# A change to a kernel

A Trainium2 kernel in Tile. Each change is traced through the code before it is run; then its result is given, and at the end why.

## The inputs

From the reference program:

~~~python
D_MODEL = 1024
BATCH = 1
SEQ = 1024
DEPTH = 2
CTX_LEN = 256
GRID_W = 64
N_EVEN = (DEPTH + 1) // 2
N_ODD = DEPTH // 2
RMS_EPS = 1e-6
NEG_INF = -1e30
MOD_INIT = 0.5
SSD_HEADS = 16
SSD_HEAD_DIM = 64
SSD_INNER = SSD_HEADS * SSD_HEAD_DIM
SSD_GROUPS = 2
SSD_STATE = 128
SSD_CONV_W = 3
SSD_CHUNK = 128
DT_MIN = 0.001
DT_MAX = 0.1
SSD_GN = SSD_GROUPS * SSD_STATE
NA_HEADS = 16
NA_HEAD_DIM = 64
NA_INNER = NA_HEADS * NA_HEAD_DIM
NA_WIN_R = 8
NA_WIN_C = 16
NA_QBLOCK = 16
NA_KCOLS = 2 * NA_WIN_C
SC_INNER = D_MODEL
SC_CONV_W = 3
D_FF = 4 * D_MODEL
OFF_X = 0
OFF_B = OFF_X + SSD_INNER
OFF_DT = OFF_B + SSD_GN
OFF_K = OFF_DT + 2 * SSD_HEADS
OFF_V = OFF_K + NA_INNER
OFF_C = OFF_V + NA_INNER
OFF_Z = OFF_C + SSD_GN
OFF_Q = OFF_Z + SSD_INNER
IN0_COLS = OFF_Q + NA_INNER
CONV0_CH = SSD_INNER + 2 * SSD_GN
kernel_name = "hybrid_ssd_natten_shortconv_dit"
~~~

The reference program's inputs, by name, type and shape:

~~~text
x: float32 [1, 1024, 1024]
c: float32 [1, 1024]
ctx: float32 [1, 256, 1024]
c_ctx: float32 [1024]
mod_w: float32 [2, 1024, 6144]
mod_b: float32 [2, 6144]
norm_mix_w: float32 [2, 1024]
norm_mlp_w: float32 [2, 1024]
mlp_w1: float32 [2, 1024, 4096]
mlp_w2: float32 [2, 4096, 1024]
ssdna_in_w: float32 [1, 1024, 5664]
ssdna_conv_w: float32 [1, 3, 1536]
ssdna_conv_b: float32 [1, 1536]
ssd_dt_bias: float32 [1, 2, 16]
ssd_a_log: float32 [1, 2, 16]
ssd_d: float32 [1, 16]
ssd_norm_w: float32 [1, 1024]
na_rpb: float32 [1, 16, 15, 31]
ssdna_out_w: float32 [1, 2048, 1024]
sc_in_w: float32 [1, 1024, 3072]
sc_conv_w: float32 [1, 3, 1024]
sc_out_w: float32 [1, 1024, 1024]
final_norm_w: float32 [1024]
~~~

## The kernel

This version passes the check below. Parts that the changes do not touch are left out, as marked.

~~~python
from contextlib import ExitStack
import numpy as np
import concourse.bass as bass
import concourse.tile as tile
from concourse import mybir
F32 = mybir.dt.float32
F32R = mybir.dt.float32r
AF = mybir.ActivationFunctionType
OP = mybir.AluOpType
PSUM = bass.MemoryType.PSUM
DRAM = bass.MemoryType.DRAM
D = 1024
S = 1024
NCTX = 256
T = S + NCTX
EPS = 1e-6
BIG = 1e30
NCH = 10
_VEC = {}
_n = 0
for _name, _w in (("c", 8), ("cctx", 8), ("modb", 96), ("nmix", 16), ("nmlp", 16), ("nfin", 8),
                  ("nssd", 8), ("dskip", 8), ("cw0", 12), ("cw1", 12), ("cw2", 12), ("cb", 12),
# ... lines 23 to 25 left out
NVEC = _n
OFF_B, OFF_DT, OFF_K = 1024, 1280, 1312
OFF_V, OFF_C, OFF_Z, OFF_Q = 2336, 3360, 3616, 4640
IN_BLOCKS = ([i * 128 for i in range(10)] + [OFF_C, OFF_C + 128, OFF_DT]
             + [OFF_Z + i * 128 for i in range(8)] + [OFF_Q + i * 128 for i in range(8)]
             + [OFF_K + i * 128 for i in range(8)] + [OFF_V + i * 128 for i in range(8)])
BLK_X, BLK_B, BLK_C, BLK_DT, BLK_Z, BLK_Q, BLK_K, BLK_V = 0, 8, 10, 12, 13, 21, 29, 37
def body(nc, tc, a, out, dump=None):
    ctx = ExitStack()
    sbuf = lambda name, bufs=1, stack=None: (stack or ctx).enter_context(
        tc.tile_pool(name=name, bufs=bufs, reuse_waits="tile"))
    psum = lambda name, bufs, stack: stack.enter_context(
        tc.tile_pool(name=name, bufs=bufs, space=PSUM, reuse_waits="tile"))
    cp = sbuf("consts")
    dp = ctx.enter_context(tc.tile_pool(name="scratch", bufs=1, space=DRAM))
    vec = cp.tile([128, NVEC], F32, name="vec")
    nc.sync.dma_start(vec, a["vecs"])
    rows = cp.tile([128, 64], F32, name="rows")
    tri = cp.tile([128, 2, 128], F32, name="tri")
    ident = cp.tile([128, 128], F32, name="ident")
    ones = cp.tile([128, 128], F32, name="ones")
    nc.vector.memset(ones, 1.0)
    neghalf = cp.tile([128, 4], F32, name="neghalf")
    nc.vector.memset(neghalf, -0.5)
    V = lambda name, i: vec[:, _VEC[name][0] + i:_VEC[name][0] + i + 1]
    VS = lambda name: vec[:, _VEC[name][0]:_VEC[name][1]]
    modv = cp.tile([128, 96], F32, name="modv")
    MV = lambda l, i, k: modv[:, l * 48 + i * 8 + k:l * 48 + i * 8 + k + 1]
    MVS = lambda l, i: modv[:, l * 48 + i * 8:l * 48 + i * 8 + 8]
    s1v = cp.tile([128, 48], F32, name="s1v")
    modc = cp.tile([128, 16], F32, name="modc")
    sc = cp.tile([128, 2, 8], F32, name="sc")
    def split(hi, lo, src):
        nc.scalar.copy(hi, src)
        nc.vector.tensor_sub(lo, src, hi.bitcast(F32))
    class Weights:
        def __init__(self, pool, srcs, wf, wh):
            self.pool, self.srcs, self.wf, self.wh = pool, srcs, wf, wh
            self.ready, self.n = [], 0
        def prefetch(self, n):
            while len(self.ready) < n and self.n < len(self.srcs):
                wf = self.pool.tile([128, 4, 128], F32, name="wf", bufs=self.wf)
                nc.sync.dma_start(wf, self.srcs[self.n])
                h = self.pool.tile([128, 4, 128], F32R, name="wh", bufs=self.wh)
                l = self.pool.tile([128, 4, 128], F32R, name="wl", bufs=self.wh)
                split(h, l, wf)
                self.ready.append((h, l))
                self.n += 1
        def take(self, n):
            self.prefetch(n)
            got, self.ready = self.ready[:n], self.ready[n:]
            return got
    halves = lambda src, kb: [src[:, i * 4:i * 4 + 4] for i in range(kb // 4)]
    def gemm(ps, ws, xs):
        n = len(xs)
        for k in range(n):
            wh, wl = ws[k // 4]
            wh, wl = wh[:, k % 4], wl[:, k % 4]
            xh, xl = xs[k]
            nc.tensor.matmul(ps, wh, xh, start=k == 0, stop=False)
            nc.tensor.matmul(ps, wh, xl, start=False, stop=False)
            nc.tensor.matmul(ps, wl, xh, start=False, stop=k == n - 1)
    def rstd_bcast(pool, alloc, acc, n):
        nt = n // 128
        p1 = alloc()
        for t in range(nt):
            nc.tensor.matmul(p1[:, t:t + 1], acc[:, t * 128:t * 128 + 128], ones[:, 0:1], start=True, stop=True)
        ms = pool.tile([128, 4], F32, name="ms", bufs=2)
        nc.vector.tensor_scalar(ms[:, :nt], p1[:, :nt], 1.0 / D, EPS, op0=OP.mult, op1=OP.add)
        r = pool.tile([128, 4], F32, name="rs", bufs=2)
        nc.gpsimd.tensor_tensor(r[:, :nt], ms[:, :nt], neghalf[:, :nt], op=OP.pow)
        t1 = pool.tile([128, 4], F32, name="nt", bufs=2)
        nc.vector.tensor_mul(t1[:, :nt], r[:, :nt], r[:, :nt])
        nc.vector.tensor_mul(t1[:, :nt], t1[:, :nt], ms[:, :nt])
        nc.vector.tensor_scalar(t1[:, :nt], t1[:, :nt], -0.5, 1.5, op0=OP.mult, op1=OP.add)
        nc.vector.tensor_mul(r[:, :nt], r[:, :nt], t1[:, :nt])
        pb = alloc()
        for t in range(nt):
            dg = pool.tile([128, 128], F32, name="dg", bufs=2)
            nc.vector.tensor_scalar(dg, ident, r[:, t:t + 1], None, op0=OP.mult)
            nc.tensor.matmul(pb[:, t * 128:t * 128 + 128], ones, dg, start=True, stop=True)
        return pb
    def sumsq(pool, acc, k, src, n):
        if k == 0:
            nc.scalar.activation(acc, src, AF.Square)
        else:
            sq = pool.tile([128, 512], F32, name="xr", bufs=3)
            nc.scalar.activation(sq[:, :n], src, AF.Square)
            nc.vector.tensor_add(acc, acc, sq[:, :n])
    def norm_apply(pool, src, pb, s1, sh, hi, lo, n):
        xr = pool.tile([128, 512], F32, name="xr", bufs=3)
        nc.vector.tensor_mul(xr[:, :n], src, pb[:, :n])
        nc.scalar.activation(xr[:, :n], xr[:, :n], AF.Identity, bias=sh, scale=s1)
        split(hi, lo, xr[:, :n])
    def mod_cols(pool, alloc, l, c0, w=256):
        mw = pool.tile([128, 8, w], F32, name="mw", bufs=1)
        nc.sync.dma_start(mw, a["mod_w"][l].rearrange("(k p) c -> p k c", p=128)[:, :, c0:c0 + w])
        acc = pool.tile([128, w], F32, name="macc", bufs=1)
        nc.vector.tensor_scalar(acc, mw[:, 0], sc[:, 0, 0:1], None, op0=OP.mult)
        for k in range(1, 8):
            nc.vector.scalar_tensor_tensor(acc, mw[:, k], sc[:, 0, k:k + 1], acc, op0=OP.mult, op1=OP.add)
        p = alloc()
        n = w // 128
        for b in range(n):
            nc.tensor.matmul(p[:, b:b + 1], acc[:, b * 128:b * 128 + 128], ones[:, 0:1], start=True, stop=True)
        o = l * 48 + c0 // 128
        nc.vector.tensor_add(modv[:, o:o + n], p[:, :n], VS("modb")[:, o:o + n])
    def scale1(dst, scale, w):
        nc.vector.scalar_tensor_tensor(dst, scale, 1.0, w, op0=OP.add, op1=OP.mult)
    th_ = cp.tile([128, 2, 8], F32, name="th0")
    cc = vec[:, 0:16].rearrange("p (s k) -> p s k", s=2)
    nc.scalar.activation(th_, cc, AF.Tanh, scale=0.5)
    nc.vector.scalar_tensor_tensor(sc, th_, 1.0, cc, op0=OP.add, op1=OP.mult)
    nc.vector.tensor_scalar(sc, sc, 0.5, None, op0=OP.mult)
    hconv = cp.tile([128, 48], F32, name="hconv")
    nc.vector.tensor_scalar(hconv, vec[:, _VEC["cw0"][0]:_VEC["cb"][1]], 0.5, None, op0=OP.mult)
    L0 = ExitStack()
    blocks = [(BLK_DT, 3), (BLK_B, 3), (BLK_B + 1, 3), (BLK_C, 2), (BLK_C + 1, 2)]
# ... lines 144 to 146 left out
    W = Weights(sbuf("w0", 1, L0), [h for b, _ in blocks for h in halves(a["in_w"][b], 8)], 2, 3)
    blocks = iter(blocks)
    hp = sbuf("h0", 1, L0)
    hh = [hp.tile([128, T], F32R, name=f"hh{k}") for k in range(8)]
    hl = [hp.tile([128, T], F32R, name=f"hl{k}") for k in range(8)]
    pst = ExitStack()
    pp = psum("ps", 1, pst)
    G = lambda: pp.tile([128, 512], F32, name="g", tag="g", bufs=4)
    R = lambda shape=(128, 512): pp.tile(list(shape), F32, name="r", tag="r", bufs=4)
    with ExitStack() as st:
        sp = sbuf("start", 1, st)
        xt = [sp.tile([128, 8, 512], F32, name=f"x{t}") for t in range(2)]
        xc = sp.tile([128, 8, 256], F32, name="xc")
        xin = a["xT"].rearrange("(k p) s -> p k s", p=128)
        mwin = a["mod_w"][0].rearrange("(k p) (i c) -> p k i c", p=128, c=1024)
        mws = []
        def load_mod(k):
            mw = sp.tile([128, 8, 2, 128], F32, name="mw0", bufs=4)
            for i in range(2):
                nc.sync.dma_start(mw[:, :, i], mwin[:, :, i, k * 128:k * 128 + 128])
            mws.append(mw)
        nc.sync.dma_start(xt[0], xin[:, :, 0:512])
        nc.sync.dma_start(ident, a["ident"])
        load_mod(0)
        nc.sync.dma_start(xt[1], xin[:, :, 512:1024])
        load_mod(1)
        nc.sync.dma_start(xc, a["ctxT"].rearrange("(k p) s -> p k s", p=128))
        for k in range(2, 8):
            load_mod(k)
        nc.sync.dma_start(rows, a["rows"])
        nc.sync.dma_start(tri, a["tri"])
        segs = [(xt[0], 0, 512), (xt[1], 512, 512), (xc, 1024, 256)]
        rbs = []
        for x, o, n in segs:
            acc = sp.tile([128, 512], F32, name="acc", bufs=2)
            for k in range(8):
                sumsq(sp, acc[:, :n], k, x[:, k], n)
            pb = rstd_bcast(sp, R, acc, n)
            rb = sp.tile([128, 512], F32, name="rb", bufs=3)
            nc.scalar.copy(rb[:, :n], pb[:, :n])
            rbs.append(rb)
        mb = VS("modb")
        for k in range(8):
            p = R()
            for i in range(2):
                for kk in range(8):
                    nc.tensor.matmul(p[:, i * 2:i * 2 + 2], mws[k][:, kk, i], sc[:, :, kk], start=kk == 0, stop=kk == 7)
            pv = p[:, 0:4].rearrange("p (i s) -> p s i", s=2)
            mk = mb[:, k:16:8]
            nc.vector.tensor_add(modv[:, k:16:8], pv[:, 0], mk)
            nc.vector.tensor_add(modc[:, k:16:8], pv[:, 1], mk)
            scale1(s1v[:, k:k + 1], MV(0, 1, k), V("nmix", k))
            scale1(s1v[:, 8 + k:9 + k], modc[:, 8 + k:9 + k], V("nmix", k))
            for (x, o, n), rb in zip(segs, rbs):
                if o < 1024:
                    s1, sh = s1v[:, k:k + 1], MV(0, 0, k)
                else:
                    s1, sh = s1v[:, 8 + k:9 + k], modc[:, k:k + 1]
                norm_apply(sp, x[:, k], rb, s1, sh, hh[k][:, o:o + n], hl[k][:, o:o + n], n)
    SEG = ((0, 512), (512, 512), (1024, 256))
    perm = lambda t, i: t[:, 0:1024].rearrange("p (r b c) -> p b r c", r=16, b=8)[:, 4 * i:4 * i + 4]
    def in_block(b, permuted=False):
        blk, nseg = next(blocks)
        assert blk == b
        ws = W.take(2)
        for i in range(nseg):
            o, n = SEG[i]
            ps = G()
            if permuted and i < 2:
                xs = [(perm(hh[k], i), perm(hl[k], i)) for k in range(8)]
            else:
                xs = [(hh[k][:, o:o + n], hl[k][:, o:o + n]) for k in range(8)]
            if i == nseg - 1:
                W.prefetch(1)
            gemm(ps[:, :n], ws, xs)
            if i == nseg - 1:
                W.prefetch(2)
            yield i, o, n, ps
    xtok = dp.tile([NCH, 128, 1024], F32, name="xtok")
    xTs = dp.tile([8, 128, 1024], F32, name="xTs")
    sz = dp.tile([8, 128, 1024], F32, name="sz")
    yoff = dp.tile([8, 128, 1024], F32, name="yoff")
    yssd = dp.tile([8, 128, 1024], F32, name="yssd")
    yna = dp.tile([8, 128, 1024], F32, name="yna")
    qd = dp.tile([2, 8, 128, S], F32, name="qd")
    kd = dp.tile([2, 8, 128, T], F32, name="kd")
    vd = dp.tile([8, 128, NCH, 2, 128], F32, name="vd")
    aTd = dp.tile([32, 1024], F32, name="aTd")
    eaTd = dp.tile([32, 1024], F32, name="eaTd")
    ep = sbuf("evict", 1, L0)
    with ExitStack() as st:
        EV = lambda dtype=F32: ep.tile([128, 512], dtype, name="ev", bufs=4)
        bp = sbuf("ssd", 1, st)
        BT = [bp.tile([128, T], F32, name=f"BT{g}") for g in range(2)]
        CT = [bp.tile([128, S], F32, name=f"CT{g}") for g in range(2)]
        btok = bp.tile([128, NCH, 256], F32, name="btok")
        dt = bp.tile([128, 2, NCH, 16], F32, name="dt")
        acu = bp.tile([128, 2, NCH, 16], F32, name="acu")
        wj = bp.tile([128, 2, NCH, 16], F32, name="wj")
        dec = bp.tile([128, 2, NCH, 16], F32, name="dec")
        s2 = ExitStack()
        dtp = sbuf("steps", 1, s2)
        vp = sbuf("conv", 1, s2)
        def conv_gemm(b, u):
            for col in (0, 1025, 1026, 1283):
                nc.gpsimd.memset(u[:, col:col + 1], 0.0)
            for i, o, n, ps in in_block(b):
                nc.scalar.copy(u[:, o + 1 + 2 * (i == 2):][:, :n], ps[:, :n])
        def conv(u, j, outs):
            w = 1282 if len(outs) == 2 else 1024
            t = vp.tile([128, 1282], F32, name="ct", bufs=2)
            nc.scalar.activation(t[:, :w], u[:, 1:1 + w], AF.Identity, bias=hconv[:, 36 + j:37 + j],
                                 scale=hconv[:, 12 + j:13 + j])
            nc.vector.scalar_tensor_tensor(t[:, :w], u[:, 0:w], hconv[:, j:j + 1], t[:, :w], op0=OP.mult, op1=OP.add)
            nc.vector.scalar_tensor_tensor(t[:, :w], u[:, 2:2 + w], hconv[:, 24 + j:25 + j], t[:, :w],
                                           op0=OP.mult, op1=OP.add)
            nc.scalar.activation(u[:, :w], t[:, :w], AF.Tanh)
            for dst, o in zip(outs, (0, 1026)):
                n = dst.shape[-1]
                nc.vector.scalar_tensor_tensor(dst, u[:, o:o + n], 1.0, t[:, o:o + n], op0=OP.add, op1=OP.mult)
        def to_tok(dst, src):
            for c0 in (0, 4, 8):
                n = min(4, NCH - c0)
                p = R((128, 4, 128))
                for c in range(n):
                    nc.tensor.transpose(p[:, c], src[:, (c0 + c) * 128:(c0 + c) * 128 + 128], ident)
                nc.scalar.copy(dst[:, c0:c0 + n], p[:, :n])
        def filler():
            for j in range(8):
                for i, o, n, ps in in_block(BLK_Z + j):
                    zt, tz = EV(), EV()
                    nc.scalar.activation(tz, ps, AF.Tanh, scale=0.5)
                    nc.scalar.activation(zt, ps, AF.Copy, scale=0.5)
                    nc.vector.scalar_tensor_tensor(zt, tz, 1.0, zt, op0=OP.add, op1=OP.mult)
                    nc.sync.dma_start(sz[j][:, o:o + n], zt)
                    yield
            for j in range(8):
                for i, o, n, ps in in_block(BLK_Q + j, True):
                    qh, ql = EV(F32R), EV(F32R)
                    nc.scalar.activation(qh, ps, AF.Copy, scale=-0.125)
                    nc.vector.scalar_tensor_tensor(ql, ps, -0.125, qh.bitcast(F32), op0=OP.mult, op1=OP.subtract)
                    nc.sync.dma_start(qd[0, j][:, o:o + n], qh.bitcast(F32))
                    nc.sync.dma_start(qd[1, j][:, o:o + n], ql.bitcast(F32))
                    yield
                for i, o, n, ps in in_block(BLK_K + j, True):
                    kh, kl = EV(F32R), EV(F32R)
                    split(kh[:, :n], kl[:, :n], ps[:, :n])
                    nc.sync.dma_start(kd[0, j][:, o:o + n], kh.bitcast(F32)[:, :n])
                    nc.sync.dma_start(kd[1, j][:, o:o + n], kl.bitcast(F32)[:, :n])
                    yield
                for i, o, n, ps in in_block(BLK_V + j, True):
                    vT = EV()
                    nc.scalar.copy(vT[:, :n], ps[:, :n])
                    yield
                    p = R((128, 4, 128))
                    nb = n // 128
                    for c in range(nb):
                        nc.tensor.transpose(p[:, c], vT[:, c * 128:c * 128 + 128], ident)
                    for s in range(2):
                        vv = EV(F32R).rearrange("p (c e) -> p c e", c=4)
                        split(vv[:, :nb, 0:64], vv[:, :nb, 64:128], p[:, :nb, s * 64:s * 64 + 64])
                        nc.sync.dma_start(vd[j][:, o // 128:o // 128 + nb, s], vv.bitcast(F32)[:, :nb])
        def steps1():
# ... lines 310 to 312 left out
            v = dtp.tile([128, 2, NCH, 16], F32, name="sv")
# ... lines 314 to 316 left out
            z = dtp.tile([128, 2, NCH, 16], F32, name="szz")
            q = dtp.tile([128, 2, NCH, 16], F32, name="sq2")
# ... lines 319 to 329 left out
            nc.vector.tensor_scalar(v, v, 0.0, None, op0=OP.max)
            nc.vector.scalar_tensor_tensor(dt, q, 2.0, v, op0=OP.mult, op1=OP.add)
            ar = dtp.tile([128, 32], F32, name="ar")
            nc.scalar.activation(ar, rows[:, 32:64], AF.Exp)
            for d in range(2):
                nc.vector.scalar_tensor_tensor(e[:, d], dt[:, d], -1.0,
                                               ar[:, None, d * 16:d * 16 + 16].to_broadcast([128, NCH, 16]),
                                               op0=OP.mult, op1=OP.mult)
        def steps2():
            p = R((128, 2, NCH, 16))
            for d in range(2):
                nc.tensor.matmul(p[:, d], tri[:, d], e[:, d], start=True, stop=True)
            nc.vector.tensor_copy(acu, p)
            nc.vector.tensor_copy(acl, p[:, :, 0:8].rearrange("p d c h -> p c d h"))
            p = R((128, 2, NCH, 16))
            nc.tensor.matmul(p, ones, e, start=True, stop=True)
            nc.vector.tensor_sub(wj, p, acu)
            nc.scalar.activation(wj, wj, AF.Exp)
            nc.vector.tensor_mul(wj, wj, dt)
            nc.scalar.activation(dec, p, AF.Exp)
        def steps3():
            aT = dtp.tile([32, 8, 128], F32, name="aT")
            eaT = dtp.tile([32, 8, 128], F32, name="eaT")
            for hf in range(2):
                p = R((128, 4, 128))
                for c in range(4):
                    nc.tensor.transpose(p[0:32, c], acl[:, hf * 4 + c].rearrange("p d h -> p (d h)"), ident)
                nc.vector.tensor_copy(aT[:, hf * 4:hf * 4 + 4], p[0:32])
                nc.scalar.activation(eaT[:, hf * 4:hf * 4 + 4], p[0:32], AF.Exp)
            nc.sync.dma_start(aTd, aT)
            nc.sync.dma_start(eaTd, eaT)
        def b_tok(g):
            to_tok(btok[:, :, g * 128:g * 128 + 128], BT[g])
        def x_tok(j, xs):
            xk = vp.tile([128, NCH, 128], F32, name="xk", bufs=1)
            to_tok(xk, xs)
            nc.sync.dma_start(xtok.rearrange("c p d -> p c d")[:, :, j * 128:j * 128 + 128], xk)
        U = lambda: vp.tile([128, 1284], F32, name="u", bufs=2)
        dtT = dtp.tile([32, T], F32, name="dtT")
        e = dtp.tile([128, 2, NCH, 16], F32, name="se")
        acl = dtp.tile([128, 8, 2, 16], F32, name="acl")
        for i, o, n, ps in in_block(BLK_DT):
            nc.scalar.copy(dtT[:, o:o + n], ps[0:32, :n])
        late = steps1
        for g in range(2):
# ... lines 375 to 377 left out
            conv(u, 8 + g, [BT[g][:, 0:1024], BT[g][:, 1024:1280]])
            late = lambda g=g: b_tok(g)
        for g in range(2):
            u = U()
# ... lines 382 to 385 left out
        for j in range(8):
            u = U()
            conv_gemm(BLK_X + j, u)
            late()
            xs = vp.tile([128, T], F32, name="xs", bufs=2)
            conv(u, j, [xs[:, 0:1024], xs[:, 1024:1280]])
            nc.sync.dma_start(xTs[j], xs[:, 0:1024])
            late = lambda j=j, xs=xs: x_tok(j, xs)
            for q in range(2):
                mod_cols(vp, R, 0, 2048 + (j * 2 + q) * 256)
        fill = filler()
        more = lambda n: [next(fill, None) for _ in range(n)]
        more(2)
        late()
# ... lines 400 to 402 left out
        def eab(d, c):
            t = zp.tile([128, 8, 128], F32, name="ld", bufs=3)
            ap = eaTd[d * 16:d * 16 + 16, c * 128:c * 128 + 128].rearrange("(j s) i -> s j i", s=2)
            for s in range(2):
                nc.sync.dma_start(t[s * 64:s * 64 + 64], ap[s][None].to_broadcast([64, 8, 128]))
            return t
        def offdiag(H, d, c, y, ea):
            for g in range(2):
                p = R((128, 4, 128))
                for j in range(4):
                    nc.tensor.matmul(p[:, j], H[:, (g * 4 + j) * 128:(g * 4 + j) * 128 + 128],
                                     CT[g][:, c * 128:c * 128 + 128], start=True, stop=True)
                nc.vector.tensor_mul(y[:, g * 4:g * 4 + 4], p, ea[:, g * 4:g * 4 + 4])
        hv = lambda t: t.rearrange("p (h e) -> p h e", h=16)
        def advance(H, d, c, xk):
            xw = zp.tile([128, 1024], F32, name="xw", bufs=2)
            nc.gpsimd.tensor_tensor(hv(xw), hv(xk), wj[:, d, c, :, None].to_broadcast([128, 16, 64]), op=OP.mult)
            H2 = zp.tile([128, 1024], F32, name="H", bufs=2)
            if H is not None:
                nc.gpsimd.tensor_tensor(hv(H2), hv(H), dec[:, d, c, :, None].to_broadcast([128, 16, 64]), op=OP.mult)
            for g in range(2):
# ... lines 424 to 427 left out
                if H is None:
                    nc.scalar.copy(o, p)
                else:
                    nc.vector.tensor_add(o, o, p)
            return H2
        def load_tok(c):
            xk = zp.tile([128, 1024], F32, name="xk2", bufs=2)
            nc.sync.dma_start(xk, xtok[c])
            return xk
        H = None
        order = (9, 8, 7, 6, 5, 4, 3, 2, 1, 0)
        xk = load_tok(9)
        for c in order:
            H0 = H
            if c > 0:
                H = advance(H0, 1, c, xk)
                if c > 1:
                    xk = load_tok(c - 1)
            if c < 8:
                y = zp.tile([128, 8, 128], F32, name="y", bufs=2)
                offdiag(H0, 1, c, y, eab(1, c))
                nc.sync.dma_start(yoff[c], y)
            more(1 if c > 7 else 2)
        def decays(g, c, cb):
            M = []
            for d in range(2):
                t = zp.tile([128, 8, 128], F32, name="abc", bufs=3)
                r0 = d * 16 + g * 8
                nc.sync.dma_start(t, aTd[r0:r0 + 8, c * 128:c * 128 + 128][None].to_broadcast([128, 8, 128]))
                M.append(t)
                for h in range(8):
                    aj = acu[:, d, c, g * 8 + h:g * 8 + h + 1]
                    nc.vector.tensor_scalar(t[:, h], t[:, h], aj, aj, op0=OP.min, op1=OP.subtract)
                nc.scalar.activation(t, t, AF.Exp)
            for d in range(2):
                t = M[d]
                for h in range(8):
                    nc.vector.scalar_tensor_tensor(t[:, h], t[:, h], dt[:, d, c, g * 8 + h:g * 8 + h + 1],
                                                   cb[:, d, g], op0=OP.mult, op1=OP.mult)
            nc.gpsimd.tensor_tensor(M[0], M[0], M[1], op=OP.add)
            return M[0]
        def diag(g, M, xk, y):
            p = R((128, 4, 128))
            for j in range(4):
                for s in range(2):
                    h = g * 8 + j * 2 + s
                    nc.tensor.matmul(p[s * 64:s * 64 + 64, j], xk[:, h * 64:h * 64 + 64], M[:, j * 2 + s],
                                     start=True, stop=True)
            nc.vector.tensor_add(y[:, g * 4:g * 4 + 4], y[:, g * 4:g * 4 + 4], p)
        def finish(c, y):
            zc = zp.tile([128, 8, 128], F32, name="ld", bufs=3)
            nc.sync.dma_start(zc, sz.rearrange("j p s -> p j s")[:, :, c * 128:c * 128 + 128])
            nc.gpsimd.tensor_tensor(y, y, zc, op=OP.mult)
            sq = zp.tile([128, 8, 128], F32, name="xw", bufs=2)
            nc.scalar.activation(sq, y, AF.Square)
            acc = zp.tile([128, 128], F32, name="yacc", bufs=1)
            nc.vector.tensor_reduce(acc, sq.rearrange("p j i -> p i j"), axis=mybir.AxisListType.X, op=OP.add)
            yield
            pb = rstd_bcast(zp, R, acc, 128)
            for j in range(8):
                nc.vector.scalar_tensor_tensor(y[:, j], y[:, j], V("nssd", j), pb[:, :128],
                                               op0=OP.mult, op1=OP.mult)
            nc.sync.dma_start(yssd.rearrange("j p s -> p j s")[:, :, c * 128:c * 128 + 128], y)
            yield
        H = None
        fin = iter(())
        xk = load_tok(8)
        for c in (8, 9, 0, 1, 2, 3, 4, 5, 6, 7):
            H0, xk0 = H, xk
            if c != 7:
                H = advance(H0, 0, c, xk)
                xk = load_tok({8: 9, 9: 0}.get(c, c + 1))
            if c < 8:
                y = zp.tile([128, 8, 128], F32, name="y", bufs=2)
                offdiag(H0, 0, c, y, eab(0, c))
                pc = R((128, 2, 128))
                for g in range(2):
                    nc.tensor.matmul(pc[:, g], BT[g][:, c * 128:c * 128 + 128], CT[g][:, c * 128:c * 128 + 128],
                                     start=True, stop=True)
                cb = zp.tile([128, 2, 2, 128], F32, name="cb", bufs=1)
                for d in range(2):
                    nc.vector.tensor_mul(cb[:, d], pc, tri[:, None, d].to_broadcast([128, 2, 128]))
                M = decays(0, c, cb)
                next(fin, None)
                more(1)
                diag(0, M, xk0, y)
                yo = zp.tile([128, 8, 128], F32, name="ld", bufs=3)
                nc.sync.dma_start(yo, yoff[c])
                xc_ = zp.tile([128, 8, 128], F32, name="ld", bufs=3)
                nc.sync.dma_start(xc_, xTs.rearrange("j p s -> p j s")[:, :, c * 128:c * 128 + 128])
                nc.gpsimd.tensor_tensor(y, y, yo, op=OP.add)
                for j in range(8):
                    nc.vector.scalar_tensor_tensor(y[:, j], xc_[:, j], V("dskip", j), y[:, j], op0=OP.mult, op1=OP.add)
                M = decays(1, c, cb)
                more(1)
                diag(1, M, xk0, y)
                fin = finish(c, y)
                next(fin)
            more(1)
        next(fin)
        s3.close()
    pst.close()
    with ExitStack() as st:
        ap_ = sbuf("na", 1, st)
        pp = psum("psna", 1, st)
        G = R = lambda shape=(128, 512): pp.tile(list(shape), F32, name="g", tag="g", bufs=3)
        R2 = lambda: pp.tile([128, 8, 128], F32, name="r2", tag="r2", bufs=2)
        mask = ap_.tile([128, 2, 384], F32, name="mask")
        nc.sync.dma_start(mask, a["mask"])
        QL = ap_.tile([128, S], F32R, name="QL")
        biases = [(ap_.tile([128, 640], F32, name=f"bi{s}"), ap_.tile([128, 384], F32, name=f"be{s}"))
                  for s in range(2)]
        for bi, be in biases:
            nc.gpsimd.memset(bi[:, 384:640], 0.0)
        heads, outs = {}, {}
        def head(h):
# ... lines 544 to 546 left out
            q = ap_.tile([128, S], F32R, name="Q", bufs=2)
            for half in (own, oth):
                nc.sync.dma_start(q[half].bitcast(F32), qd[0, j][own])
            k = ap_.tile([128, T], F32R, name="K", bufs=2)
            nc.sync.dma_start(k[own].bitcast(F32), kd[0, j][own])
            nc.sync.dma_start(k[oth].bitcast(F32), kd[1, j][own])
            v = ap_.tile([128, NCH, 128], F32R, name="V", bufs=2)
# ... lines 554 to 559 left out
        def scores(h, b):
# ... lines 561 to 571 left out
            P = ap_.tile([128, 640], F32, name="P", bufs=3)
            mn = ap_.tile([128, 4], F32, name="mn", bufs=6)
# ... lines 574 to 586 left out
            return P, s0, s1
        def turn(b, P, s0, s1, PT):
            bq, w0 = b % 4, 384 - (s1 - s0) * 128
            pt = R2()
            for m in range(2):
                nc.tensor.transpose(pt[:, 4 + m], P[:, 384 + m * 128:512 + m * 128], ident)
            for sl in range(s0, s1):
                nc.tensor.transpose(pt[:, 3 - sl], P[:, w0 + (sl - s0) * 128:][:, :128], ident)
            for lo, hi in (((0, 2), (3, 5)) if b == 0 else ((3 - s1, 5),)):
                split(PT[0][:, lo:hi, bq], PT[1][:, lo:hi, bq], pt[:, 1 + lo:1 + hi])
        def values(h, hf, PT):
            j, s = h // 2, h % 2
            VV = heads[h][2]
            if s == 0 and hf == 0:
                outs[j] = ap_.tile([128, S], F32, name="yt", bufs=1)
            yt = outs[j]
            own, oth = slice(s * 64, s * 64 + 64), slice(64 - s * 64, 128 - s * 64)
            po = pp.tile([128, 512], F32, name="v", tag="v", bufs=1)
# ... lines 605 to 618 left out
            tmp = ap_.tile([128, 512], F32, name="tmp", bufs=1)
# ... lines 620 to 624 left out
        AHEAD = 2
# ... lines 626 to 628 left out
        for i in range(128 + AHEAD):
# ... lines 630 to 634 left out
            if k >= 0:
                h, b = k // 8, k % 8
                if b % 4 == 0:
                    PT = [ap_.tile([128, 5, 4, 128], F32R, name="PT", bufs=4) for _ in range(2)]
# ... lines 639 to 649 left out
        for _, v in late:
# ... lines 651 to 654 left out
    def mlp_srcs(l):
        for g in range(8):
            for f in range(4):
                srcs.extend(halves(a["mlp_w1"][l, g * 4 + f], 8))
            srcs.extend(a["mlp_w2"][l, g, b] for b in range(8))
# ... lines 660 to 666 left out
    W = Weights(sbuf("w1", 1, M0), srcs, 2, 4)
    xp = sbuf("x", 1, M0)
    np_ = sbuf("nrm", 1, M0)
    x = [[xp.tile([128, 512], F32, name=f"x{k}_{t}") for k in range(8)] for t in range(2)]
    pp = psum("ps2", 1, M0)
    G = lambda: pp.tile([128, 512], F32, name="g", tag="g", bufs=5)
    R = lambda shape=(128, 512): pp.tile(list(shape), F32, name="r", tag="r", bufs=3)
# ... lines 674 to 677 left out
    def resid(t, k, ps, gate, last):
        nc.vector.scalar_tensor_tensor(x[t][k], ps, gate, x[t][k], op0=OP.mult, op1=OP.add)
        if last:
            if k == 0:
                accs[t] = np_.tile([128, 512], F32, name="acc", bufs=2)
            sumsq(np_, accs[t], k, x[t][k], 512)
    def proj(kb, ys, gate, last, reload=False):
        order = [(b, t) for b in range(6) for t in range(2)] + [(6, 0), (7, 0), (6, 1), (7, 1)]
        ws, n = {}, kb // 4
        for b, t in order:
            if b not in ws or (reload and t == 1 and b > 5):
                ws[b] = W.take(n)
            ps = G()
            gemm(ps, ws[b], ys[t])
            if b < 6 and t == 1 or reload and b > 5 or (b, t) == (7, 1):
                W.prefetch(2)
            resid(t, b, ps, gate(b), last)
    with ExitStack() as st:
        yp = [sbuf(f"y{t}", 1, st) for t in range(2)]
        lp = sbuf("yl", 1, st)
        ys = [[], []]
        for t in range(2):
            for k in range(16):
                yf = lp.tile([128, 512], F32, name="yf", bufs=3)
                src = yssd if k < 8 else yna
                nc.sync.dma_start(yf, src[k % 8][:, t * 512:t * 512 + 512])
                yh = yp[t].tile([128, 512], F32R, name=f"yh{k}")
                yl = yp[t].tile([128, 512], F32R, name=f"yl{k}")
                split(yh, yl, yf)
                ys[t].append((yh, yl))
        proj(16, ys, lambda b: MV(0, 2, b), True, True)
    hp = sbuf("h", 1, M0)
    ap_ = sbuf("act", 1, M0)
    hs = [[(hp.tile([128, 512], F32R, name=f"hh{k}_{t}"), hp.tile([128, 512], F32R, name=f"hl{k}_{t}"))
           for k in range(8)] for t in range(2)]
    def norm(w, l, i, col):
        s1 = s1v[:, col:col + 8]
        scale1(s1, MVS(l, i + 1), w)
        for t in range(2):
            pb = rstd_bcast(np_, R, accs[t], 512)
            for k in range(8):
                norm_apply(np_, x[t][k], pb, s1[:, k:k + 1], MV(l, i, k), hs[t][k][0], hs[t][k][1], 512)
    def mlp(l, between):
        for g in range(8):
            aa = [[], []]
            for f in range(4):
                ws = W.take(2)
                for t in range(2):
                    ps = G()
                    gemm(ps, ws, hs[t])
                    r = tp.tile([128, 512], F32, name="relu", bufs=3)
                    nc.scalar.activation(r, ps, AF.Relu)
                    ah = ap_.tile([128, 512], F32R, name="ah", bufs=16)
                    al = ap_.tile([128, 512], F32R, name="al", bufs=16)
                    nc.scalar.activation(ah, r, AF.Square)
                    nc.vector.tensor_mul(r, r, r)
                    nc.vector.tensor_sub(al, r, ah.bitcast(F32))
                    aa[t].append((ah, al))
            proj(4, aa, lambda b: MV(l, 5, b), g == 7)
            between(g)
    norm(VS("nmlp")[:, 0:8], 0, 3, 16)
    def fill(g):
        for q in range(6):
            mod_cols(tp, R, 1, (g * 6 + q) * 128, 128)
    with ExitStack() as st:
        tp = sbuf("tmp0", 1, st)
        mlp(0, fill)
    norm(VS("nmix")[:, 8:16], 1, 0, 24)
    ys = [[], []]
    with ExitStack() as st:
        tp = sbuf("tmp1", 1, st)
        for j in range(8):
            C = tp.tile([128, 1024], F32, name="C", bufs=1)
            u = tp.tile([128, 1026], F32, name="u", bufs=1)
            t3 = tp.tile([128, 1024], F32, name="t3", bufs=1)
            for col in (0, 1025):
                nc.gpsimd.memset(u[:, col:col + 1], 0.0)
            for kind, blk in enumerate((8 + j, 16 + j, j)):
                ws = W.take(2)
                for t in range(2):
# ... lines 758 to 761 left out
                    if kind == 0:
                        nc.scalar.copy(C[:, o:o + 512], ps)
                    elif kind == 1:
                        nc.vector.tensor_mul(u[:, 1 + o:513 + o], ps, C[:, o:o + 512])
                    else:
                        nc.scalar.activation(tt, u[:, 1 + o:513 + o], AF.Copy, scale=V("sw1", j))
                        nc.vector.scalar_tensor_tensor(tt, u[:, o:o + 512], V("sw0", j), tt, op0=OP.mult, op1=OP.add)
                        nc.vector.scalar_tensor_tensor(tt, u[:, 2 + o:514 + o], V("sw2", j), tt,
                                                       op0=OP.mult, op1=OP.add)
                        nc.vector.tensor_mul(tt, tt, ps)
                        ah = ap_.tile([128, 512], F32R, name="ah", bufs=16)
                        al = ap_.tile([128, 512], F32R, name="al", bufs=16)
                        split(ah, al, tt)
                        ys[t].append((ah, al))
    proj(8, ys, lambda b: MV(1, 2, b), True)
    norm(VS("nmlp")[:, 8:16], 1, 3, 32)
    tp = sbuf("tmp2", 1, M0)
    mlp(1, lambda g: None)
    for t in range(2):
        pb = rstd_bcast(np_, R, accs[t], 512)
        for k in range(8):
            o = tp.tile([128, 512], F32, name="relu", bufs=3)
            nc.vector.scalar_tensor_tensor(o, x[t][k], V("nfin", k), pb, op0=OP.mult, op1=OP.mult)
            nc.sync.dma_start(out[k * 128:k * 128 + 128, t * 512:t * 512 + 512], o)
    if dump:
# ... lines 787 to 789 left out
def _blocks(w, kb):
    k, n = w.shape
    return np.ascontiguousarray(w.reshape(kb, 128, n // 128, 128).transpose(2, 1, 0, 3))
def layout(x, c, ctx, c_ctx, mod_w, mod_b, norm_mix_w, norm_mlp_w, mlp_w1, mlp_w2, ssdna_in_w, ssdna_conv_w,
           ssdna_conv_b, ssd_dt_bias, ssd_a_log, ssd_d, ssd_norm_w, na_rpb, ssdna_out_w, sc_in_w, sc_conv_w,
           sc_out_w, final_norm_w):
    cols = lambda v: np.asarray(v).reshape(-1, 128).T
    ch = np.r_[0:1280, 1280:1536]
    vecs = [cols(c[0]), cols(c_ctx), cols(mod_b.reshape(-1)), cols(norm_mix_w), cols(norm_mlp_w), cols(final_norm_w),
            cols(ssd_norm_w[0]), cols(np.repeat(ssd_d[0], 64))]
    vecs += [cols(ssdna_conv_w[0, t][ch]) for t in range(3)] + [cols(ssdna_conv_b[0][ch])]
    vecs += [cols(sc_conv_w[0, t]) for t in range(3)]
    inw = np.asarray(ssdna_in_w[0])
# ... lines 803 to 813 left out
    tri = np.stack([i[:, None] <= i[None], i[:, None] >= i[None]], 1).astype(np.float32)
# ... lines 815 to 824 left out
def kernel(**inputs):
    import concourse.bacc as _bacc
    from concourse.bass_utils import run_bass_kernel_spmd as _run
    arrs = layout(**{k: np.asarray(v) for k, v in inputs.items()})
    nc = _bacc.Bacc("TRN2", target_bir_lowering=False, num_devices=1)
    aps = {n: nc.dram_tensor("in_" + n, v.shape, mybir.dt.from_np(v.dtype), kind="ExternalInput").ap()
           for n, v in arrs.items()}
    out = nc.dram_tensor("out_T", (D, S), F32, kind="ExternalOutput").ap()
    with tile.TileContext(nc) as tc:
        body(nc, tc, aps, out)
    r = _run(nc, [{"in_" + n: v for n, v in arrs.items()}], core_ids=[0])
    return np.ascontiguousarray(r.results[0]["out_T"].T)[None]
~~~

## The check

Each version is built for the chip and then run in the instruction-level simulator with its race detector on. The run must end, and the outputs must be finite and agree with the reference within bounds. A version can fail by a data race, a semaphore race, a deadlock, NaN or inf, wrong values, a read of memory that it has not written, or a refusal by the build. The simulator fills memory that was never written with NaN and refuses most reads of bytes that still belong to an earlier tile. Tile gives a tile its slot at its first write; tiles of one tag take their slots in the order in which the code first writes them, while other ready work may be reordered; a deadlock over slots is found when the kernel is built. The race detector takes semaphore waits and drains, with what follows from them, as order. Queue order serves between TensorE's matmuls and transposes, except in the row-tile case below; on another engine it does not order a compute instruction's write after an earlier compute instruction's read, whatever the distance. It also counts as data races, when nothing orders them, two engines on one PSUM bank and 32-partition quadrant, reads included; two matmuls from different row tiles of one tiling mode into one bank and quadrant; and two Pool instructions in which different Q7 cores both read or both write the same 16 partitions, the cores being counted from each operand's start partition. A wait on an engine's compute instruction covers its earlier compute instructions. Most reads of SBUF or PSUM bytes last written under another tensor's name are refused, padding included.

## Change 1, to the kernel above

~~~diff
--- before.py
+++ after.py
@@ -105,31 +105,39 @@
             nc.vector.tensor_scalar(dg, ident, r[:, t:t + 1], None, op0=OP.mult)
             nc.tensor.matmul(pb[:, t * 128:t * 128 + 128], ones, dg, start=True, stop=True)
         return pb
-    def sumsq(pool, acc, k, src, n):
+    def sumsq(pool, acc, k, src, n, eng=nc.vector):
         if k == 0:
             nc.scalar.activation(acc, src, AF.Square)
         else:
             sq = pool.tile([128, 512], F32, name="xr", bufs=3)
             nc.scalar.activation(sq[:, :n], src, AF.Square)
-            nc.vector.tensor_add(acc, acc, sq[:, :n])
+            eng.tensor_tensor(acc, acc, sq[:, :n], op=OP.add)
     def norm_apply(pool, src, pb, s1, sh, hi, lo, n):
         xr = pool.tile([128, 512], F32, name="xr", bufs=3)
         nc.vector.tensor_mul(xr[:, :n], src, pb[:, :n])
         nc.scalar.activation(xr[:, :n], xr[:, :n], AF.Identity, bias=sh, scale=s1)
         split(hi, lo, xr[:, :n])
-    def mod_cols(pool, alloc, l, c0, w=256):
-        mw = pool.tile([128, 8, w], F32, name="mw", bufs=1)
-        nc.sync.dma_start(mw, a["mod_w"][l].rearrange("(k p) c -> p k c", p=128)[:, :, c0:c0 + w])
-        acc = pool.tile([128, w], F32, name="macc", bufs=1)
-        nc.vector.tensor_scalar(acc, mw[:, 0], sc[:, 0, 0:1], None, op0=OP.mult)
-        for k in range(1, 8):
-            nc.vector.scalar_tensor_tensor(acc, mw[:, k], sc[:, 0, k:k + 1], acc, op0=OP.mult, op1=OP.add)
-        p = alloc()
+    def mod_cols(pool, alloc, l, cols, w):
+        def load(c0):
+            mw = pool.tile([128, 8, w], F32, name="mw", bufs=1)
+            nc.sync.dma_start(mw, a["mod_w"][l].rearrange("(k p) c -> p k c", p=128)[:, :, c0:c0 + w])
+            return mw
         n = w // 128
-        for b in range(n):
-            nc.tensor.matmul(p[:, b:b + 1], acc[:, b * 128:b * 128 + 128], ones[:, 0:1], start=True, stop=True)
-        o = l * 48 + c0 // 128
-        nc.vector.tensor_add(modv[:, o:o + n], p[:, :n], VS("modb")[:, o:o + n])
+        mw = load(cols[0])
+        yield
+        for c0 in cols:
+            acc = pool.tile([128, w], F32, name="macc", bufs=1)
+            nc.vector.tensor_scalar(acc, mw[:, 0], sc[:, 0, 0:1], None, op0=OP.mult)
+            for k in range(1, 8):
+                nc.vector.scalar_tensor_tensor(acc, mw[:, k], sc[:, 0, k:k + 1], acc, op0=OP.mult, op1=OP.add)
+            if c0 != cols[-1]:
+                mw = load(c0 + w)
+            yield
+            p = alloc()
+            for b in range(n):
+                nc.tensor.matmul(p[:, b:b + 1], acc[:, b * 128:b * 128 + 128], ones[:, 0:1], start=True, stop=True)
+            o = l * 48 + c0 // 128
+            nc.vector.tensor_add(modv[:, o:o + n], p[:, :n], VS("modb")[:, o:o + n])
     def scale1(dst, scale, w):
         nc.vector.scalar_tensor_tensor(dst, scale, 1.0, w, op0=OP.add, op1=OP.mult)
     th_ = cp.tile([128, 2, 8], F32, name="th0")
@@ -167,26 +175,22 @@
             mws.append(mw)
         nc.sync.dma_start(xt[0], xin[:, :, 0:512])
         nc.sync.dma_start(ident, a["ident"])
-        load_mod(0)
+        for k in range(3):
+            load_mod(k)
         nc.sync.dma_start(xt[1], xin[:, :, 512:1024])
-        load_mod(1)
-        nc.sync.dma_start(xc, a["ctxT"].rearrange("(k p) s -> p k s", p=128))
-        for k in range(2, 8):
-            load_mod(k)
-        nc.sync.dma_start(rows, a["rows"])
-        nc.sync.dma_start(tri, a["tri"])
+        load_mod(3)
         segs = [(xt[0], 0, 512), (xt[1], 512, 512), (xc, 1024, 256)]
-        rbs = []
-        for x, o, n in segs:
+        mb = VS("modb")
+        rbs = {}
+        def stats(i):
+            x, o, n = segs[i]
             acc = sp.tile([128, 512], F32, name="acc", bufs=2)
             for k in range(8):
-                sumsq(sp, acc[:, :n], k, x[:, k], n)
+                sumsq(sp, acc[:, :n], k, x[:, k], n, nc.gpsimd)
             pb = rstd_bcast(sp, R, acc, n)
-            rb = sp.tile([128, 512], F32, name="rb", bufs=3)
-            nc.scalar.copy(rb[:, :n], pb[:, :n])
-            rbs.append(rb)
-        mb = VS("modb")
-        for k in range(8):
+            rbs[i] = sp.tile([128, 512], F32, name="rb", bufs=3)
+            nc.scalar.copy(rbs[i][:, :n], pb[:, :n])
+        def mod0(k):
             p = R()
             for i in range(2):
                 for kk in range(8):
@@ -197,12 +201,33 @@
             nc.vector.tensor_add(modc[:, k:16:8], pv[:, 1], mk)
             scale1(s1v[:, k:k + 1], MV(0, 1, k), V("nmix", k))
             scale1(s1v[:, 8 + k:9 + k], modc[:, 8 + k:9 + k], V("nmix", k))
-            for (x, o, n), rb in zip(segs, rbs):
-                if o < 1024:
-                    s1, sh = s1v[:, k:k + 1], MV(0, 0, k)
-                else:
-                    s1, sh = s1v[:, 8 + k:9 + k], modc[:, k:k + 1]
-                norm_apply(sp, x[:, k], rb, s1, sh, hh[k][:, o:o + n], hl[k][:, o:o + n], n)
+        def apply(i, k):
+            x, o, n = segs[i]
+            if i < 2:
+                s1, sh = s1v[:, k:k + 1], MV(0, 0, k)
+            else:
+                s1, sh = s1v[:, 8 + k:9 + k], modc[:, k:k + 1]
+            norm_apply(sp, x[:, k], rbs[i], s1, sh, hh[k][:, o:o + n], hl[k][:, o:o + n], n)
+        stats(0)
+        for k in range(8):
+            mod0(k)
+            if 4 <= k + 4 < 8:
+                load_mod(k + 4)
+            if k == 3:
+                nc.sync.dma_start(xc, a["ctxT"].rearrange("(k p) s -> p k s", p=128))
+                nc.sync.dma_start(rows, a["rows"])
+                nc.sync.dma_start(tri, a["tri"])
+                W.prefetch(1)
+            apply(0, k)
+            if k == 2:
+                stats(1)
+                for m in range(2):
+                    apply(1, m)
+            if k >= 2:
+                apply(1, k)
+        stats(2)
+        for k in range(8):
+            apply(2, k)
     SEG = ((0, 512), (512, 512), (1024, 256))
     perm = lambda t, i: t[:, 0:1024].rearrange("p (r b c) -> p b r c", r=16, b=8)[:, 4 * i:4 * i + 4]
     def in_block(b, permuted=False):
@@ -243,6 +268,7 @@
         dt = bp.tile([128, 2, NCH, 16], F32, name="dt")
         acu = bp.tile([128, 2, NCH, 16], F32, name="acu")
         wj = bp.tile([128, 2, NCH, 16], F32, name="wj")
+        nb = bp.tile([128, 2, 8, 16], F32, name="nb")
         dec = bp.tile([128, 2, NCH, 16], F32, name="dec")
         s2 = ExitStack()
         dtp = sbuf("steps", 1, s2)
@@ -347,6 +373,8 @@
             nc.scalar.activation(wj, wj, AF.Exp)
             nc.vector.tensor_mul(wj, wj, dt)
             nc.scalar.activation(dec, p, AF.Exp)
+            nc.scalar.activation(nb, dt[:, :, 0:8], AF.Ln)
+            nc.vector.tensor_sub(nb, nb, acu[:, :, 0:8])
         def steps3():
             aT = dtp.tile([32, 8, 128], F32, name="aT")
             eaT = dtp.tile([32, 8, 128], F32, name="eaT")
@@ -364,6 +392,8 @@
             xk = vp.tile([128, NCH, 128], F32, name="xk", bufs=1)
             to_tok(xk, xs)
             nc.sync.dma_start(xtok.rearrange("c p d -> p c d")[:, :, j * 128:j * 128 + 128], xk)
+        mods = mod_cols(vp, R, 0, range(2048, 6144, 256), 256)
+        next(mods)
         U = lambda: vp.tile([128, 1284], F32, name="u", bufs=2)
         dtT = dtp.tile([32, T], F32, name="dtT")
         e = dtp.tile([128, 2, NCH, 16], F32, name="se")
@@ -389,10 +419,15 @@
             late()
             xs = vp.tile([128, T], F32, name="xs", bufs=2)
             conv(u, j, [xs[:, 0:1024], xs[:, 1024:1280]])
-            nc.sync.dma_start(xTs[j], xs[:, 0:1024])
+            for i in range(2):
+                xd = EV()
+                nc.scalar.activation(xd, xs[:, i * 512:i * 512 + 512], AF.Copy, scale=V("dskip", j))
+                nc.sync.dma_start(xTs[j][:, i * 512:i * 512 + 512], xd)
             late = lambda j=j, xs=xs: x_tok(j, xs)
-            for q in range(2):
-                mod_cols(vp, R, 0, 2048 + (j * 2 + q) * 256)
+            next(mods, None)
+            next(mods, None)
+        for _ in mods:
+            pass
         fill = filler()
         more = lambda n: [next(fill, None) for _ in range(n)]
         more(2)
@@ -455,15 +490,18 @@
                 r0 = d * 16 + g * 8
                 nc.sync.dma_start(t, aTd[r0:r0 + 8, c * 128:c * 128 + 128][None].to_broadcast([128, 8, 128]))
                 M.append(t)
-                for h in range(8):
-                    aj = acu[:, d, c, g * 8 + h:g * 8 + h + 1]
-                    nc.vector.tensor_scalar(t[:, h], t[:, h], aj, aj, op0=OP.min, op1=OP.subtract)
-                nc.scalar.activation(t, t, AF.Exp)
+                col = slice(g * 8, g * 8 + 8)
+                if d == 0:
+                    for h in range(8):
+                        nc.scalar.activation(t[:, h], t[:, h], AF.Exp, bias=nb[:, d, c, g * 8 + h:g * 8 + h + 1])
+                else:
+                    nc.gpsimd.tensor_tensor(t, t, nb[:, d, c, col, None].to_broadcast([128, 8, 128]), op=OP.add)
+                    nc.scalar.activation(t, t, AF.Exp)
             for d in range(2):
                 t = M[d]
                 for h in range(8):
                     nc.vector.scalar_tensor_tensor(t[:, h], t[:, h], dt[:, d, c, g * 8 + h:g * 8 + h + 1],
-                                                   cb[:, d, g], op0=OP.mult, op1=OP.mult)
+                                                   cb[:, d, g], op0=OP.min, op1=OP.mult)
             nc.gpsimd.tensor_tensor(M[0], M[0], M[1], op=OP.add)
             return M[0]
         def diag(g, M, xk, y):
@@ -484,9 +522,7 @@
             nc.vector.tensor_reduce(acc, sq.rearrange("p j i -> p i j"), axis=mybir.AxisListType.X, op=OP.add)
             yield
             pb = rstd_bcast(zp, R, acc, 128)
-            for j in range(8):
-                nc.vector.scalar_tensor_tensor(y[:, j], y[:, j], V("nssd", j), pb[:, :128],
-                                               op0=OP.mult, op1=OP.mult)
+            nc.vector.tensor_mul(y, y, pb[:, None, :128].to_broadcast([128, 8, 128]))
             nc.sync.dma_start(yssd.rearrange("j p s -> p j s")[:, :, c * 128:c * 128 + 128], y)
             yield
         H = None
@@ -516,8 +552,7 @@
                 xc_ = zp.tile([128, 8, 128], F32, name="ld", bufs=3)
                 nc.sync.dma_start(xc_, xTs.rearrange("j p s -> p j s")[:, :, c * 128:c * 128 + 128])
                 nc.gpsimd.tensor_tensor(y, y, yo, op=OP.add)
-                for j in range(8):
-                    nc.vector.scalar_tensor_tensor(y[:, j], xc_[:, j], V("dskip", j), y[:, j], op0=OP.mult, op1=OP.add)
+                nc.gpsimd.tensor_tensor(y, y, xc_, op=OP.add)
                 M = decays(1, c, cb)
                 more(1)
                 diag(1, M, xk0, y)
@@ -703,7 +738,12 @@
                 nc.sync.dma_start(yf, src[k % 8][:, t * 512:t * 512 + 512])
                 yh = yp[t].tile([128, 512], F32R, name=f"yh{k}")
                 yl = yp[t].tile([128, 512], F32R, name=f"yl{k}")
-                split(yh, yl, yf)
+                if k < 8:
+                    nc.scalar.activation(yh, yf, AF.Copy, scale=V("nssd", k))
+                    nc.vector.scalar_tensor_tensor(yl, yf, V("nssd", k), yh.bitcast(F32),
+                                                   op0=OP.mult, op1=OP.subtract)
+                else:
+                    split(yh, yl, yf)
                 ys[t].append((yh, yl))
         proj(16, ys, lambda b: MV(0, 2, b), True, True)
     hp = sbuf("h", 1, M0)
@@ -733,15 +773,16 @@
                     nc.vector.tensor_mul(r, r, r)
                     nc.vector.tensor_sub(al, r, ah.bitcast(F32))
                     aa[t].append((ah, al))
+                between()
+                between()
             proj(4, aa, lambda b: MV(l, 5, b), g == 7)
-            between(g)
     norm(VS("nmlp")[:, 0:8], 0, 3, 16)
-    def fill(g):
-        for q in range(6):
-            mod_cols(tp, R, 1, (g * 6 + q) * 128, 128)
     with ExitStack() as st:
         tp = sbuf("tmp0", 1, st)
-        mlp(0, fill)
+        mods = mod_cols(tp, R, 1, range(0, 6144, 128), 128)
+        mlp(0, lambda: next(mods, None))
+        for _ in mods:
+            pass
     norm(VS("nmix")[:, 8:16], 1, 0, 24)
     ys = [[], []]
     with ExitStack() as st:
@@ -776,7 +817,7 @@
     proj(8, ys, lambda b: MV(1, 2, b), True)
     norm(VS("nmlp")[:, 8:16], 1, 3, 32)
     tp = sbuf("tmp2", 1, M0)
-    mlp(1, lambda g: None)
+    mlp(1, lambda: None)
     for t in range(2):
         pb = rstd_bcast(np_, R, accs[t], 512)
         for k in range(8):
~~~

### Trace

1. Hunks in order.
- `sumsq` gains `eng`; the add goes through `eng.tensor_tensor`.
- `mod_cols` becomes a generator over `cols`: `mw` and `macc` (one slot each), an `alloc()` PSUM tile, `modv` columns.
- The start block is cut into `stats`, `mod0` and `apply`; loads are reordered; `mw0` (4 slots), `rbs`, one `W.prefetch(1)`.
- A new `nb` [128,2,8,16] in pool "ssd"; `steps2` fills it by `AF.Ln` and a subtract.
- `mods` is started before `BLK_DT`, stepped twice per `j`, then drained.
- `xTs` now gets x times `dskip`, through two "ev" tiles per `j`.
- `decays`: bias `nb`, `Exp`, then `min` with `dt`.
- `finish`: one broadcast multiply; `nssd` moves to the load of `yf`.
- The `dskip` loop becomes a Pool add.
- `mlp` calls `between()` twice per `f`.

2. `sumsq` on Pool. Operands are `acc[:, :n]`, written by ScalarE at k=0, and `sq`, written by ScalarE under tag "xr". Both are SBUF F32, so Pool may touch them. Every operand starts at partition 0 and spans 128, so core k holds the same 16 partitions in each add. The chain on `acc` is ordinary read-after-write through tiles, and Tile places those waits. The matmul in `rstd_bcast` reads `acc` after the eighth add.

3. Does `mw0` with four slots lock up? `load_mod` runs for 0, 1, 2, then `xt[1]`, then 3. In the loop, `mod0(0)` reads `mws[0]`, then `load_mod(4)` takes its slot; k=3 gives `load_mod(7)`, and k=4 gives 8, which fails `4 <= k + 4 < 8`. `mws` is appended in order 0..7, so `mws[k]` is right. The SP queue behind `load_mod(4)` holds things that `mod0(0)` does not need: `mod0(0)` needs load 0, `sc`, `vec` and a PSUM slot. `xc`, `rows` and `tri` come at k=3; `stats(2)` reads `xc` only after the loop. `stats(0)` needs `xt[0]` and `ident`, both issued ahead. No cycle.

4. Are all blocks of `hh`, `hl` written? Segment 0: k=0..7. Segment 1: at k=2, m=0 and 1, then `apply(1, 2)` by `if k >= 2`, up to 7. Segment 2: 0..7. `apply(i, k)` reads `s1v[:, k]` and `modv` column k for i < 2, and `s1v[:, 8 + k]` and `modc` column k for i = 2, all written by `mod0(k)` before it; for m=0,1 the `mod0` calls are two trips older. `rbs[1]` is written in `stats(1)` just before. Three `rb` tiles, three slots; `acc` has two slots and the third comes after the first pair is consumed. Covered.

5. `W.prefetch(1)` at k=3 makes one `ready` pair. `in_block(BLK_DT)` calls `take(2)`, whose `prefetch(2)` adds one. `wf` holds 2 and `wh` 3, and the source order stays `self.n`. This shifts time only.

6. `mod_cols` by hand, first call: cols 2048..5888, 16 entries. The first `next` loads 2048. The second computes `macc` for 2048, loads 2304 and yields. The third does the matmuls and add for 2048, then computes 2304. After 1 + 16 nexts the sixteenth `macc` is done and its matmuls are pending; `for _ in mods` finishes them. `load(c0 + w)` is guarded by `c0 != cols[-1]`, so column 6144 is never asked for. The new `mw` is written after all reads of the old in program order. `macc` is rewritten after its matmuls. Column o = 16..47 receives everything.
Second call: 48 entries of 128; 8·4·2 = 64 calls of `next(mods, None)` exhaust it before the drain. `tp` and `R` are alive throughout. Layer 1 columns 48..95 are done before `norm(..., 1, 0, 24)`.

7. Space, since `nb` adds 1024 B in the phase where pools "ssd", "steps" and "conv" are open. Consts about 4256; w0 16384; h0 81920; evict 8192; ssd 34816 with `nb`; steps as printed 19584; conv 45184 with padding. Sum: 4256 + 16384 = 20640; 102560; 110752; 145568; 165152; 210336. The SBUF page of the Trainium skill gives about 208 KiB usable. Slack is about 2,500 B on the printed tiles. Lines of `steps1` are left out and could hold more, but no printed line shows such a tile. The scan phase's `zp` is smaller than steps plus conv.

8. `nb` names: `filler` assigns its own local `nb = n // 128`, so `steps2` and `decays` see the tile. It is written whole, [128,2,8,16] from `dt[:, :, 0:8]`, and `decays` runs only for c < 8. `steps2` must run before the scan; `acu` has the same writer. Whose bytes these are is settled.

9. Is the algebra of `decays` right? Old: exp(min(a_i, a_j) − a_j)·dt_j·cb. New: exp(a_i + ln dt_j − a_j) = dt_j·exp(a_i − a_j), then min with dt_j, then cb. Since min(dt·e, dt) = dt·min(e, 1), these agree. The d=1 form adds `nb[:, d, c, col, None]` on Pool, shape [128,8,128], SBUF only, then one `Exp`. Each `t[:, h]` uses its own head's column. dt is a softplus, so it is positive and its log finite unless it underflows; `steps1` is partly left out.

10. The question the clamp raises: the old order clamped before `Exp`, the new one after. In the masked half a_i − a_j is positive and grows with the decay summed over up to 127 steps. Strong heads with dt near 0.1 and a decay rate in the tens would pass 88, and fp32 `Exp` gives +inf there. The next instruction is `op0=OP.min` with finite `dt`, giving dt, then `op1=OP.mult` with `cb`, which is finite and zero in that half. No inf minus inf or inf times zero arises, as `min` comes first. An inf could therefore exist in `t` for a moment but does not reach `M`. The drawn `ssd_a_log` is not printed, so whether it occurs at all stays open; a check of intermediates would be the only way for it to fail.

11. `xTs` halves: `xd` is a 512-wide "ev" tile, ScalarE `Copy` with scale `V("dskip", j)`, where channel j·128+p matches the partition. Two DMAs fill columns 0..1023. Later y + yo + xc_ is the old sum. `xk` for tokens still comes from unscaled `xs`. The "ev" ring of four is recycled after each DMA and shared in program order with `filler`.

12. `finish`: `nc.vector.tensor_mul(y, y, pb[:, None, :128]...)` has one PSUM input, which the PSUM page allows VectorE. `nssd` now multiplies `yf` for k < 8: `yh` = rounded yf·w, `yl` = yf·w − yh, with the same per-channel column. The statistic was taken before this weight in both versions, so the product is unchanged. For k ≥ 8 `split` remains.

13. The Pool adds of `yo` and `xc_` into `y` follow each other on the same partitions and same start, with the tile dependence ordered. `ld` order is unchanged: eab, yo, xc_, zc.

14. Weighing: no schedule-certain fault was found. The riskiest access is the unclamped `Exp` in `decays`, closed for the outputs by `op0=OP.min, op1=OP.mult`; next is the slack of about 2,500 B. The forecast is a pass, with a non-finite intermediate as the main doubt.

Verdict before the run: it passes the check (chance of passing: 71 in 100).

### Result

The version produced NaN or inf.

~~~text
NonfiniteError: dt.float32@abc_3535_set:[[1024, 128], [1, 128]]_acted has 1431 nonfinite elements, 8.734130859375%
~~~

## Trying a fix

Step 10 found it: `abc_3535` with 128 by 128 elements is one head of the `d == 0` `Exp`, whose 1431 non-finite results are refused before `op0=OP.min` runs. The exponent itself must be bounded in both directions; one minimum with `acu` ahead of the branch does that.

~~~diff
--- before.py
+++ after.py
@@ -492,4 +492,5 @@
                 M.append(t)
                 col = slice(g * 8, g * 8 + 8)
+                nc.vector.tensor_tensor(t, t, acu[:, d, c, col, None].to_broadcast([128, 8, 128]), op=OP.min)
                 if d == 0:
                     for h in range(8):
~~~

With min(a_i, a_j), the exponent min(a_i, a_j) − a_j + ln dt_j is at most ln dt_j up to rounding, so neither `Exp` form can overflow. `nb`, the per-head bias and the Pool add stay. The line adds no tile, and both inputs start at partition 0. What remains is that the refusal came early in the forward scan, so a later fault in `finish` or the streamed `mod_cols` could still show. Chance of passing: 87 in 100.

The patched version passed the check.

The run confirms that the early `OP.min` removes the non-finite values; the patched version was not run on a chip. The patch cures the overflow and keeps `nb`, at the cost of one more VectorE instruction on each `t`. The `d == 1` overflow was not shown by a run of its own. For that branch, a constant upper limit after the Pool add, below 88 and no lower than any ln dt_j, would by the algebra also serve; it was not run.

## Why change 1 failed

The rule is the check's: NaN or inf in the result of an `Exp` fails, even on the way. Before the change, `op0=OP.min, op1=OP.subtract` kept every exponent at or below zero ahead of `Exp`. On a chip (not run) the code's later `min` with a finite `dt`, then the masked `cb`, would give finite numbers if `Exp` overflows to +inf, so harm is unlikely.

The trace in hindsight. Step 10 found the place and the way to fail, a check of intermediates, but left open whether the overflow occurs. The check's list of faults has "NaN or inf" without limiting it to the outputs. Step 14 named a non-finite intermediate as its main doubt and still forecast a pass; that forecast was false.

The size could be gauged. `DT_MAX = 0.1` is printed, and the sum runs over up to 127 steps, so a decay rate of 16 with every dt at 0.1, for example, gives about 203 for a_i − a_j, or about 201 with ln dt_j, far past 88. The drawn `ssd_a_log` is not printed, so this was a strong risk rather than a certainty; the deleted `OP.min` was the only bound ahead of `Exp`.

Step 9's "these agree" holds for the final values up to rounding, since the later `min` turns an inf into dt_j; it says nothing of the inf that the new order passes through in fp32. Two slips of counting change nothing: step 2's "eighth add" is the seventh, since k=0 is a `Square` into `acc`, and step 4's "two trips older" holds for m = 0 only, `mod0(1)` being one trip older. The space sum in step 7 stands, and the patched version, which adds no tile, passed with it.

To carry over. When a change moves a clamp from before an `Exp` to after it, make sure that the exponent cannot overflow on the masked elements either, because a check of intermediates fails on an inf that a later `min` would remove.
